# Rearranging the hidden-state transposes over the PSUM banks and splitting the first MLP up-product into token quarters

A Trainium2 kernel in raw Bass, reviewed for correctness before it was run.

## The reference

~~~python
import jax, jax.numpy as jnp
from jax import lax
import numpy as np
D_MODEL = 1024
BATCH = 1
SEQ = 1024
DEPTH = 1
HEAD_DIM = 64
NSA_HEADS = 8
NSA_KV = 2
SWA_HEADS = 8
SWA_KV = 2
SWA_WINDOW = 128
NSA_CMP_LEN = 32
NSA_CMP_STRIDE = 16
NSA_CMP_HIDDEN = 4 * HEAD_DIM
NSA_SEL_LEN = 64
NSA_TOP_N = 16
NSA_WINDOW = 512
BLOCK_Q = 128
SEL_Q_BLOCK = 64
D_FF = 4 * D_MODEL
LN_EPS = 1e-5
NEG_INF = -1e30
FORCE_SCORE = 1e9
NSA_Q = NSA_HEADS * HEAD_DIM
NSA_KVW = NSA_KV * HEAD_DIM
SWA_Q = SWA_HEADS * HEAD_DIM
SWA_KVW = SWA_KV * HEAD_DIM
IN_SIZES = (NSA_Q, NSA_KVW, NSA_KVW, NSA_KVW, NSA_KVW, NSA_KVW, NSA_KVW, 3 * NSA_HEADS, SWA_Q, SWA_KVW, SWA_KVW, D_MODEL, D_MODEL)
IN_COLS = sum(IN_SIZES)
kernel_name = "nsa_swa_sink_hybrid_deepnorm"
def split_offsets():
    offs, acc = [], 0
    for s in IN_SIZES[:-1]:
        acc += s
        offs.append(acc)
    return offs
def layer_norm(x, g, b):
    xf = x.astype(jnp.float32)
    mu = jnp.mean(xf, -1, keepdims=True)
    var = jnp.mean(jnp.square(xf - mu), -1, keepdims=True)
    y = (xf - mu) * lax.rsqrt(var + LN_EPS)
    return (y * g.astype(jnp.float32) + b.astype(jnp.float32)).astype(x.dtype)
def alibi_slopes(n):
    return jnp.exp2(-8.0 * jnp.arange(1, n + 1, dtype=jnp.float32) / n)
def banded_attention(q, k, v, slopes, window, sinks=None):
    B, S, H, dh = q.shape
    G = k.shape[2]
    R = H // G
    nb = S // BLOCK_Q
    nprev = window // BLOCK_Q
    pad = nprev * BLOCK_Q
    def band(z):
        zp = jnp.pad(z, ((0, 0), (pad, 0), (0, 0), (0, 0))).reshape(B, nb + nprev, BLOCK_Q, G, dh)
        return jnp.concatenate([zp[:, i:i + nb] for i in range(nprev + 1)], axis=2)
    kb, vb = band(k), band(v)
    qb = q.reshape(B, nb, BLOCK_Q, G, R, dh)
    scores = jnp.einsum('bnqgrd,bnkgd->bgrnqk', qb, kb).astype(jnp.float32) * (dh ** -0.5)
    blk = jnp.arange(nb)[:, None] * BLOCK_Q
    t = blk + jnp.arange(BLOCK_Q)[None, :]
    s = blk - pad + jnp.arange((nprev + 1) * BLOCK_Q)[None, :]
    dist = t[:, :, None] - s[:, None, :]
    valid = (dist >= 0) & (dist < window) & (s[:, None, :] >= 0)
    scores = scores - slopes.reshape(G, R, 1, 1, 1) * dist
    scores = jnp.where(valid, scores, NEG_INF)
    if sinks is not None:
        sink = jnp.broadcast_to(sinks.astype(jnp.float32).reshape(1, G, R, 1, 1, 1), scores.shape[:-1] + (1,))
        probs = jax.nn.softmax(jnp.concatenate([scores, sink], -1), -1)[..., :-1]
    else:
        probs = jax.nn.softmax(scores, -1)
    out = jnp.einsum('bgrnqk,bnkgd->bnqgrd', probs.astype(v.dtype), vb)
    return out.reshape(B, S, G, R, dh)
def compress_blocks(blocks, pos, w1, w2):
    h = jax.nn.gelu(jnp.einsum('bclgd,ldf->bcgf', blocks + pos[:, None, :], w1))
    return jnp.einsum('bcgf,fd->bcgd', h, w2)
def selection_overlap(n_c, n_sel):
    ci = jnp.arange(n_c)[:, None] * NSA_CMP_STRIDE
    sj = jnp.arange(n_sel)[None, :] * NSA_SEL_LEN
    ov = jnp.minimum(ci + NSA_CMP_LEN, sj + NSA_SEL_LEN) - jnp.maximum(ci, sj)
    return jnp.clip(ov, 0, None).astype(jnp.float32) / NSA_CMP_LEN
def selected_attention(q, k, v, sel, slopes):
    B, S, G, R, dh = q.shape
    k_top = sel.shape[-1]
    nq = S // SEL_Q_BLOCK
    n_keys = k_top * NSA_SEL_LEN
    k_t = k.transpose(0, 2, 1, 3)
    v_t = v.transpose(0, 2, 1, 3)
    bi = jnp.arange(B)[:, None, None]
    gi = jnp.arange(G)[None, :, None]
    offs = jnp.arange(NSA_SEL_LEN)
    scale = dh ** -0.5
    def one_block(args):
        qb, ib, tb = args
        pos = (ib[..., None] * NSA_SEL_LEN + offs).reshape(B, G, -1)
        kg = k_t[bi, gi, pos].reshape(B, G, SEL_Q_BLOCK, n_keys, dh)
        vg = v_t[bi, gi, pos].reshape(B, G, SEL_Q_BLOCK, n_keys, dh)
        sc = jnp.einsum('bqgrd,bgqnd->bgrqn', qb, kg).astype(jnp.float32) * scale
        dist = tb[:, None] - pos.reshape(B, G, 1, SEL_Q_BLOCK, n_keys)
        sc = sc - slopes.reshape(1, G, R, 1, 1) * dist
        p = jax.nn.softmax(jnp.where(dist >= 0, sc, NEG_INF), -1)
        return jnp.einsum('bgrqn,bgqnd->bqgrd', p.astype(vg.dtype), vg)
    qs = q.reshape(B, nq, SEL_Q_BLOCK, G, R, dh).transpose(1, 0, 2, 3, 4, 5)
    ids = sel.reshape(B, G, nq, SEL_Q_BLOCK, k_top).transpose(2, 0, 1, 3, 4)
    ts = jnp.arange(S).reshape(nq, SEL_Q_BLOCK)
    out = lax.map(one_block, (qs, ids, ts))
    return out.transpose(1, 0, 2, 3, 4, 5).reshape(B, S, G, R, dh)
def nsa_attention(q, kc, vc, ks, vs, kw, vw, gates, slopes, pos_k, w1k, w2k, pos_v, w1v, w2v):
    B, S, G, R, dh = q.shape
    scale = dh ** -0.5
    n_c = (S - NSA_CMP_LEN) // NSA_CMP_STRIDE + 1
    n_sel = S // NSA_SEL_LEN
    k_top = min(NSA_TOP_N, n_sel)
    t = jnp.arange(S)
    idx = jnp.arange(n_c)[:, None] * NSA_CMP_STRIDE + jnp.arange(NSA_CMP_LEN)[None, :]
    k_cmp = compress_blocks(kc[:, idx], pos_k, w1k, w2k)
    v_cmp = compress_blocks(vc[:, idx], pos_v, w1v, w2v)
    sc = jnp.einsum('bsgrd,bcgd->bgrsc', q, k_cmp).astype(jnp.float32) * scale
    blk_end = jnp.arange(n_c) * NSA_CMP_STRIDE + NSA_CMP_LEN - 1
    c_valid = blk_end[None, :] <= t[:, None]
    has_block = (t >= NSA_CMP_LEN - 1).astype(jnp.float32)[:, None]
    p_cmp = jax.nn.softmax(jnp.where(c_valid, sc, NEG_INF), -1) * has_block
    o_cmp = jnp.einsum('bgrsc,bcgd->bsgrd', p_cmp.astype(v_cmp.dtype), v_cmp)
    imp = jnp.einsum('bgrsc,cj->bgsj', p_cmp, selection_overlap(n_c, n_sel))
    j = jnp.arange(n_sel)[None, :]
    cur = (t // NSA_SEL_LEN)[:, None]
    forced = (j == 0) | (j == cur) | (j == cur - 1)
    causal = j * NSA_SEL_LEN <= t[:, None]
    imp = jnp.where(forced, FORCE_SCORE, jnp.where(causal, imp, -FORCE_SCORE))
    _, sel = lax.top_k(imp, k_top)
    o_slc = selected_attention(q, ks, vs, sel, slopes)
    o_win = banded_attention(q.reshape(B, S, G * R, dh), kw, vw, slopes, NSA_WINDOW)
    g = jax.nn.sigmoid(gates.astype(jnp.float32)).astype(q.dtype).reshape(B, S, G, R, 3)
    return g[..., 0:1] * o_cmp + g[..., 1:2] * o_slc + g[..., 2:3] * o_win
def hybrid_mixer(u, w_in, pos_k, w1k, w2k, pos_v, w1v, w2v, sinks, w_branch_a, w_branch_b, w_out):
    B, S, _ = u.shape
    q_a, kc, vc, ks, vs, kw, vw, g_a, q_b, k_b, v_b, gate_a, gate_b = jnp.split(u @ w_in, split_offsets(), axis=-1)
    def heads(z, n):
        return z.reshape(B, S, n, HEAD_DIM)
    slopes = alibi_slopes(SWA_HEADS + NSA_HEADS)
    o_a = nsa_attention(q_a.reshape(B, S, NSA_KV, NSA_HEADS // NSA_KV, HEAD_DIM),
                        heads(kc, NSA_KV), heads(vc, NSA_KV), heads(ks, NSA_KV), heads(vs, NSA_KV),
                        heads(kw, NSA_KV), heads(vw, NSA_KV), g_a, slopes[SWA_HEADS:],
                        pos_k, w1k, w2k, pos_v, w1v, w2v)
    o_b = banded_attention(heads(q_b, SWA_HEADS), heads(k_b, SWA_KV), heads(v_b, SWA_KV),
                           slopes[:SWA_HEADS], SWA_WINDOW, sinks)
    y_a = o_a.reshape(B, S, NSA_Q) @ w_branch_a
    y_b = o_b.reshape(B, S, SWA_Q) @ w_branch_b
    merged = jax.nn.sigmoid(gate_a) * y_a + jax.nn.sigmoid(gate_b) * y_b
    return merged @ w_out
def setup_inputs(seed: int = 0) -> dict:
    key = jax.random.key(seed)
    ks = jax.random.split(key, 18)
    beta = (8.0 * DEPTH) ** -0.25
    def nrm(k, shape, scale):
        return jax.random.normal(k, shape, jnp.float32) * scale
    return {
        "x": nrm(ks[0], (BATCH, SEQ, D_MODEL), 1.0),
        "w_in": nrm(ks[1], (DEPTH, D_MODEL, IN_COLS), D_MODEL ** -0.5),
        "cmp_pos_k": nrm(ks[2], (DEPTH, NSA_CMP_LEN, HEAD_DIM), 0.02),
        "cmp_w1_k": nrm(ks[3], (DEPTH, NSA_CMP_LEN, HEAD_DIM, NSA_CMP_HIDDEN), (NSA_CMP_LEN * HEAD_DIM) ** -0.5),
        "cmp_w2_k": nrm(ks[4], (DEPTH, NSA_CMP_HIDDEN, HEAD_DIM), NSA_CMP_HIDDEN ** -0.5),
        "cmp_pos_v": nrm(ks[5], (DEPTH, NSA_CMP_LEN, HEAD_DIM), 0.02),
        "cmp_w1_v": nrm(ks[6], (DEPTH, NSA_CMP_LEN, HEAD_DIM, NSA_CMP_HIDDEN), (NSA_CMP_LEN * HEAD_DIM) ** -0.5),
        "cmp_w2_v": nrm(ks[7], (DEPTH, NSA_CMP_HIDDEN, HEAD_DIM), NSA_CMP_HIDDEN ** -0.5),
        "sink_logits": nrm(ks[8], (DEPTH, SWA_HEADS), 0.5),
        "w_branch_a": nrm(ks[9], (DEPTH, NSA_Q, D_MODEL), beta * NSA_Q ** -0.5),
        "w_branch_b": nrm(ks[10], (DEPTH, SWA_Q, D_MODEL), beta * SWA_Q ** -0.5),
        "w_out": nrm(ks[11], (DEPTH, D_MODEL, D_MODEL), beta * D_MODEL ** -0.5),
        "ln1_g": 1.0 + nrm(ks[12], (DEPTH, D_MODEL), 0.02),
        "ln1_b": nrm(ks[13], (DEPTH, D_MODEL), 0.02),
        "w_up": nrm(ks[14], (DEPTH, D_MODEL, D_FF), D_MODEL ** -0.5),
        "w_down": nrm(ks[15], (DEPTH, D_FF, D_MODEL), beta * D_FF ** -0.5),
        "ln2_g": 1.0 + nrm(ks[16], (DEPTH, D_MODEL), 0.02),
        "ln2_b": nrm(ks[17], (DEPTH, D_MODEL), 0.02),
    }
def reference(x, w_in, cmp_pos_k, cmp_w1_k, cmp_w2_k, cmp_pos_v, cmp_w1_v, cmp_w2_v, sink_logits,
              w_branch_a, w_branch_b, w_out, ln1_g, ln1_b, w_up, w_down, ln2_g, ln2_b):
    alpha = (2.0 * DEPTH) ** 0.25
    h = x
    for l in range(DEPTH):
        mix = hybrid_mixer(h, w_in[l], cmp_pos_k[l], cmp_w1_k[l], cmp_w2_k[l], cmp_pos_v[l], cmp_w1_v[l],
                           cmp_w2_v[l], sink_logits[l], w_branch_a[l], w_branch_b[l], w_out[l])
        h = layer_norm(alpha * h + mix, ln1_g[l], ln1_b[l])
        ff = jnp.square(jax.nn.relu(h @ w_up[l])) @ w_down[l]
        h = layer_norm(alpha * h + ff, ln2_g[l], ln2_b[l])
    return h
_drawn_inputs = setup_inputs
def setup_inputs(seed=0):
    import zlib
    import numpy as np
    out = dict(_drawn_inputs(seed))
    spreads = {}
    factors = {'cmp_pos_k': 8.0,
     'cmp_w1_k': 8.0,
     'cmp_w2_k': 7.933,
     'cmp_pos_v': 8.0,
     'cmp_w1_v': 3.642,
     'sink_logits': 8.0,
     'ln1_g': 2.774,
     'ln2_g': 8.172,
     'ln2_b': 8.219,
     'ln1_b': 6.667}
    for name, (base, spread) in spreads.items():
        noise = np.random.default_rng([zlib.crc32(name.encode()), seed]).standard_normal(out[name].shape)
        drawn = base * np.exp(spread * noise) if base else spread * noise
        out[name] = __import__('jax').numpy.asarray(drawn.astype(out[name].dtype))
    for name, factor in factors.items():
        out[name] = (out[name] * factor).astype(out[name].dtype)
    return out
~~~

## The kernel before

This version passed the check below.

Parts that the change does not touch are left out, as marked.

~~~python
from contextlib import ExitStack
import numpy as np
import concourse.bass as bass
from concourse import mybir
F32 = mybir.dt.float32
F32R = mybir.dt.float32r
ALU = mybir.AluOpType
ACT = mybir.ActivationFunctionType
P = 128
SEQ = 1024
D_MODEL = 1024
HEAD_DIM = 64
HEADS = 8
KV = 2
R = HEADS // KV
CMP_LEN = 32
CMP_STRIDE = 16
CMP_HIDDEN = 4 * HEAD_DIM
SWA_WINDOW = 128
NSA_WINDOW = 512
D_FF = 4 * D_MODEL
LN_EPS = 1e-5
MASKED = 2.0 ** 100
ALPHA = 2.0 ** 0.25
QB = SEQ // P
KT = D_MODEL // P
HALF = 512
CB = 64
CT = CMP_LEN * HEAD_DIM // P
BRANCHES = 3
CHUNK = 2
CHUNKS = D_FF // (CHUNK * P)
KVW = KV * HEAD_DIM
COL_QA = 0
COL_KC = HEADS * HEAD_DIM
COL_VC = COL_KC + KVW
COL_KS = COL_VC + KVW
COL_VS = COL_KS + KVW
COL_KW = COL_VS + KVW
COL_VW = COL_KW + KVW
COL_GA = COL_VW + KVW
COL_QB = COL_GA + BRANCHES * HEADS
COL_KB = COL_QB + HEADS * HEAD_DIM
COL_VB = COL_KB + KVW
COL_GATE_A = COL_VB + KVW
COL_GATE_B = COL_GATE_A + D_MODEL
SLOPES = [2.0 ** (-8.0 * (i + 1) / (2 * HEADS)) for i in range(2 * HEADS)]
GATES = 2 * D_MODEL // P
TURNS = {"swa": 1, "nsa": 3}
PT_RING = 4
EAGER = {"sums": 0.14, "stage_high": -0.22}
HANDOVER = 0.15
GELU_IN = (2.0 / np.pi) ** 0.5
# ... lines 54 to 96 left out
def attention_orders(units, mixer, q_free, score_free, block_free):
# ... lines 98 to 150 left out
    while any(len(ends[kind]) < len(work[kind]) for kind in work):
        ready = []
        for engine, kinds in engines.items():
            for rank, kind in enumerate(kinds):
# ... lines 155 to 158 left out
                if all(len(ends[k]) >= count for k, count in need.items()):
                    start = max([free[engine]] + [ends[k][count - 1] + HANDOVER for k, count in need.items() if count > 0])
                    ready.append((start - EAGER.get(kind, 0.0), rank, engine, kind, n, start))
        _, _, engine, kind, n, start = min(ready)
        u, i = work[kind][n]
# ... lines 164 to 167 left out
def layer(nc, x, w_in, pos_k, w1_k, w2_k, pos_v, w1_v, w2_v, sinks, w_branch_a, w_branch_b, w_out,
# ... lines 169 to 174 left out
    def sem(name):
        return ctx.enter_context(nc.semaphore(name))
# ... lines 177 to 195 left out
    wd_last_lo = [sb(f"wd_last_lo{i}", 50 + 4 * i, [P, D_MODEL], F32R) for i in range(2)]
    xh = sb("xh", 58, [P, KT, SEQ], F32R)
    xl = sb("xl", 90, [P, KT, SEQ], F32R)
    t_slc = sb("t_slc", 58, [P, SEQ + P])
    t_win = sb("t_win", 205, [P, NSA_WINDOW + P])
# ... lines 201 to 215 left out
    wo_lo = sb("wo_lo", 90, [P, KT, D_MODEL], F32R)
    hh = sb("hh", 58, [P, KT, SEQ], F32R)
    hl = sb("hl", 90, [P, KT, SEQ], F32R)
    kcs = [sb(f"kcs{i}", 122 + 4 * i, [P, SEQ]) for i in range(2 * KV)]
    cx = [sb(f"cx{i}", 138 + 8 * i, [P, CT, KV, CB]) for i in range(2)]
# ... lines 221 to 233 left out
    sg = [sb(f"sg{i}", 170 + 8 * i, [P, 2, SEQ]) for i in range(2)]
    acc = sb("acc", 122, [P, QB, D_MODEL])
    mst_hi = [sb(f"mst_hi{i}", 154 + 4 * i, [P, KT, P], F32R) for i in range(2)]
    mst_lo = [sb(f"mst_lo{i}", 162 + 4 * i, [P, KT, P], F32R) for i in range(2)]
    relu = [sb(f"relu{i}", 154 + 4 * i, [P, SEQ]) for i in range(2)]
    usq = [sb(f"usq{i}", 162 + 4 * i, [P, SEQ]) for i in range(2)]
    row_raw = [sb(f"row_raw{i}", 170 + 4 * i, [P, D_MODEL]) for i in range(2)]
    ln_g = sb("ln_g", 178, [P, D_MODEL])
    ln_b = sb("ln_b", 182, [P, D_MODEL])
    wd_hi = [sb(f"wd_hi{i}", 186 + 4 * i, [P, D_MODEL], F32R) for i in range(2)]
    x_raw = [sb(f"x_raw{i}", 194 + 4 * i, [P, D_MODEL]) for i in range(2)]
    x_first = x_raw + [sb(f"x_first{i}", 170 + 4 * i, [P, D_MODEL]) for i in range(2)]
    g_in = sb("g_in", 194, [P, 2 * 2 * P])
    g_t = sb("g_t", 196, [P, 2 * 2 * P])
    g_u = sb("g_u", 198, [P, 2 * 2 * P])
    g_out = sb("g_out", 200, [P, 2, 2, KV, CB])
    vT = sb("vT", 194, [P, SEQ])
    gaT = sb("gaT", 198, [P, SEQ])
    wd_lo = [sb(f"wd_lo{i}", 194 + 4 * i, [P, D_MODEL], F32R) for i in range(2)]
    k_hi["cmp"] = sb("k_hi_cmp", 202, [P, KV, CB], F32R)
    k_lo["cmp"] = sb("k_lo_cmp", 202.5, [P, KV, CB], F32R)
    v_hl["cmp"] = sb("v_hl_cmp", 203, [P, 1, KV, 2 * HEAD_DIM], F32R)
    gate = sb("gate", 204, [P, QB, BRANCHES * HEADS])
    wo_raw = sb("wo_raw", 202, [P, D_MODEL])
    gates_dram = nc.dram_tensor("gates", [2, KT, P, SEQ], F32, kind="Internal").ap()
    sums2 = sb("sums2", 202, [P, QB, 2])
    mv2 = sb("mv2", 202.125, [P, QB, 2])
    rstd2 = sb("rstd2", 202.25, [P, QB, 3])
    squares = sb("squares", 203, [P, D_MODEL])
    ps = ctx.enter_context(nc.psum_tensor("ps", [P, 8, HALF], F32))
    def wide(bank):
        return ps[:, bank:bank + 2, :].rearrange("p a b -> p (a b)")
    def score_row(part):
        first, banks = score_bank[part]
        return ps[:, first:first + banks, :].rearrange("p a b -> p (a b)")
    def tiles(bank):
        return ps[:, bank:bank + 2, :].rearrange("p a (b c) -> p (a b) c", c=P)
    SCORE_BANKS = {"swa": (4, 5), "nsa": (0, 1, 2, 3)}
    TURN_BANKS = {"swa": (6,), "nsa": (4, 5, 6)}
    OUT_BANK = 7
    HIDDEN_BANK, SMALL_BANK = 6, 7
    POS_BANK = 3
    H_BANK = (4, 6, 0, 2, 4, 6, 4, 6)
    Y_BANK = ((0, 2), (4, 6))
    const_ready = sem("const_ready")
    window_masks_ready = sem("window_masks_ready")
    masks_ready = sem("masks_ready")
    pool_step = sem("pool_step")
    small_in = sem("small_in")
    sinks_in = sem("sinks_in")
    cmp_w_in = sem("cmp_w_in")
    x_in = [sem(f"x_in{i}") for i in range(4)]
    x_turned = [sem(f"x_turned{i}") for i in range(2)]
    xh_ready = [sem(f"xh_ready{i}") for i in range(2)]
    xl_ready = [sem(f"xl_ready{i}") for i in range(2)]
    w_loaded = [sem(f"w_loaded{i}") for i in range(2)]
    w_hi_ready = [sem(f"w_hi_ready{i}") for i in range(2)]
    w_lo_ready = [sem(f"w_lo_ready{i}") for i in range(2)]
    product_done = [sem(f"product_done{i}") for i in range(2)]
    product_taken = [sem(f"product_taken{i}") for i in range(2)]
    pos_turned = sem("pos_turned")
    pos_ready = sem("pos_ready")
    kc_ready = sem("kc_ready")
    vc_ready = sem("vc_ready")
    cx_ready = sem("cx_ready")
    hidden_done = sem("hidden_done")
    hidden_copied = sem("hidden_copied")
    tanh_done = sem("tanh_done")
    gelu_step = sem("gelu_step")
    gelu_ready = sem("gelu_ready")
    cmp_done = sem("cmp_done")
    cmp_hi_ready = sem("cmp_hi_ready")
    cmp_lo_ready = sem("cmp_lo_ready")
    kv_hi_ready = sem("kv_hi_ready")
    kv_lo_ready = sem("kv_lo_ready")
    v_turned = sem("v_turned")
    v_hi_ready = sem("v_hi_ready")
    v_lo_ready = sem("v_lo_ready")
    gate_ready = sem("gate_ready")
    gate_fixed = sem("gate_fixed")
    consts_done = sem("consts_done")
    q_hi_ready = sem("q_hi_ready")
    q_lo_ready = sem("q_lo_ready")
    scores_done = sem("scores_done")
    row_max = sem("row_max")
# ... lines 319 to 354 left out
    xres_in = [sem(f"xres_in{i}") for i in range(2)]
    z_ready = [sem(f"z_ready{i}") for i in range(2)]
    ln_step = sem("ln_step")
    var_ready = sem("var_ready")
# ... lines 359 to 373 left out
    hh_ready = sem("hh_ready")
    hl_ready = sem("hl_ready")
    residual_ready = sem("residual_ready")
    relu_ready = [sem(f"relu_ready{i}") for i in range(2)]
# ... lines 378 to 385 left out
    for u in units:
        u["buffer"] = {"swa": f"swa{u['step'] % 2}", "slc": "slc", "wc": "wc"}[u["kind"]]
        before = last_unit_of.get(u["buffer"])
        u["buffer_free"] = before["block0"] + len(before["blocks"]) if before else 0
        last_unit_of[u["buffer"]] = u
    parts_of = [sum(len(u["parts"]) for u in units if u["step"] <= step) for step in range(STEPS)]
# ... lines 392 to 406 left out
    SWA_STEPS = sum(u["kind"] == "swa" for u in units)
    SWA_BLOCKS = sum(len(u["blocks"]) for u in units if u["kind"] == "swa")
    SWA_SEGS = sum(len(u["segs"]) for u in units if u["kind"] == "swa")
# ... lines 410 to 424 left out
    W_COLS = ([COL_QB, COL_QB + P, COL_KB, COL_VB, COL_QB + 2 * P, COL_QB + 3 * P]
              + [col + j * P for j in range(KT) for col in (COL_GATE_A, COL_GATE_B)]
              + [COL_KC, COL_VC] + [COL_QA + j * P for j in range(4)] + [COL_KS, COL_VS, COL_KW, COL_VW, COL_GA])
    GATE_USE = 3
    NSA_USE = GATE_USE + KT
    UP_USE = ((len(W_COLS) + 1) // 2, len(W_COLS) // 2)
    def wait_taken(engine, slot, uses):
        if GATE_USE < uses <= NSA_USE:
            engine.wait_ge(gate_copied[slot], uses - GATE_USE)
        elif uses > 0:
            engine.wait_ge(product_taken[slot], uses if uses <= GATE_USE else uses - KT)
    SHIFTED_BY_POOL = QB - 1
    def columns(w, col):
# ... lines 438 to 544 left out
    def _(pool):
# ... lines 546 to 566 left out
        def place_sinks(u):
            at_least(pool, probs_turned, u["buffer_free"])
            keys = u["parts"][0][0]["keys"]
            pool.tensor_copy(probs(u)[:, :, keys], sink_neg[:, R * u["g"]:R * (u["g"] + 1)]).then_inc(sinks_placed, 1)
        def scale_probs(u, part):
            pool.wait_ge(scale_ready, u["part0"] + part + 1)
            for s in u["parts"][part]:
                row = probs(u)[:, s["r"], s["at"]:s["at"] + s["keys"]]
# ... lines 575 to 589 left out
        for kind in range(2):
            for g in range(KV):
                seq = kcs[2 * kind + g][:, :].rearrange("p (c t two) -> p two t c", t=CT // 2, two=2)
                for late in range(2):
                    rows = slice(late * CT // 2, (late + 1) * CT // 2)
                    pos = posT[:, kind * CT + late * CT // 2:kind * CT + (late + 1) * CT // 2]
                    pool.tensor_tensor(cx[kind][:, rows, g, 0:CB - 1], seq[:, 0, :, late:late + CB - 1],
                                       pos.unsqueeze(2).to_broadcast([P, CT // 2, CB - 1]),
                                       ALU.add).then_inc(cx_ready, 1)
        pool.wait_ge(product_done[0], UP_USE[0])
        pool.iota(t_slc[:, :], [[-1, SEQ + P]], base=SEQ, channel_multiplier=1,
                  allow_small_or_imprecise_dtypes=True).then_inc(masks_ready, 1)
# ... lines 602 to 638 left out
    def _(act):
        def split_x(n, slot, tile):
            act.wait_ge(x_turned[slot], n + 1)
            act.activation(xh[:, :, bass.ds(tile * P, P)], tiles(4 + 2 * slot), ACT.Copy).then_inc(xh_ready[slot], 1)
        def split_w(slot, n):
            act.wait_ge(w_loaded[slot], (n + 1) * 16)
# ... lines 645 to 650 left out
        def keys_high(what, slot, n):
            act.wait_ge(product_done[slot], n + 1)
            for g in range(KV):
                rows = slice(g * HEAD_DIM, (g + 1) * HEAD_DIM)
# ... lines 655 to 662 left out
        def product_out(dst, slot, n):
            act.wait_ge(product_done[slot], n + 1)
            act.activation(dst, wide(2 * slot), ACT.Copy).then_inc(product_taken[slot], 1)
        split_w(0, 1)
        product_out(qb_[:, 0, :], 0, 0)
# ... lines 668 to 676 left out
        def stage_queries(u):
            step = u["step"]
            at_least(act, scores_done, q_free[step])
            for r in range(R):
                rows = slice((r % 2) * HEAD_DIM, (r % 2 + 1) * HEAD_DIM)
                act.activation(q_st[mixer(u)][step % 2][rows, r, :],
                               heads_out(u)[rows, 2 * u["g"] + r // 2, u["qb"] * P:(u["qb"] + 1) * P],
                               ACT.Copy, scale=query_scale(u, r)).then_inc(q_hi_ready, 1)
        def exps(u, part):
            p, m = probs(u), mixer(u)
            for s in u["parts"][part]:
# ... lines 688 to 713 left out
        def gate_out(b):
            side, j = b % 2, b // 2
            act.wait_ge(product_done[side], GATE_USE + j + 1)
            at_least(act, gate_stored[side], 16 * j)
            act.activation(gate_raw[side][:, :], wide(2 * side), ACT.Copy).then_inc(gate_copied[side], 1)
        def attention(m):
            for n, (what, u, i) in enumerate(orders[m]["act"]):
# ... lines 721 to 739 left out
        act.wait_ge(o_ready, 2 * SWA_STEPS)
        act.wait_ge(product_done[0], NSA_USE + 1)
        for g in range(KV):
            rows = slice(g * HEAD_DIM, (g + 1) * HEAD_DIM)
            act.activation(kcs[g][0:HEAD_DIM, :], wide(0)[rows, :], ACT.Copy).then_inc(kc_ready, 1)
            act.activation(kcs[g][HEAD_DIM:P, 0:SEQ - 1], wide(0)[rows, 1:SEQ],
                           ACT.Copy).then_inc(kc_ready if g == 0 else product_taken[0], 1)
        split_w(1, NSA_USE + 1)
        for i in range(2):
# ... lines 749 to 751 left out
        act.wait_ge(hidden_done, 1)
        act.activation(g_in[:, :], ps[:, HIDDEN_BANK, :], ACT.Copy).then_inc(hidden_copied, 1)
        act.wait_ge(gelu_step, 3)
        act.activation(g_u[:, :], g_t[:, :], ACT.Tanh, scale=float(GELU_IN)).then_inc(tanh_done, 1)
# ... lines 756 to 770 left out
        product_out(vT[:, :], 1, NSA_USE + 4)
        act.wait_ge(product_done[1], UP_USE[1])
        branch_high(1, 0)
        product_out(gaT[:, :], 0, NSA_USE + 5)
        values_high("win", 2)
        act.wait_ge(product_done[0], UP_USE[0])
        attention("nsa")
        def merge(i, more):
# ... lines 779 to 820 left out
        for t in range(QB):
            act.wait_ge(h_turned, t + 1)
            act.activation(hh[:, :, t * P:(t + 1) * P], tiles(H_BANK[t]), ACT.Copy).then_inc(hh_ready, 1)
        def relu_out(slot, c):
            act.wait_ge(product_done[slot], c + (UP_USE[slot] + 1))
            at_least(act, usq_ready[slot], c)
            act.activation(relu[slot][:, :], wide(2 * slot), ACT.Relu).then_inc(relu_ready[slot], 1)
        def hidden_high(slot, c, parity):
            act.wait_ge(usq_ready[slot], c + 1)
# ... lines 830 to 856 left out
        for slot in range(CHUNK):
            act.wait_ge(row_loaded[slot], CHUNKS * 16)
            act.wait_ge(product_done[slot], UP_USE[slot] + CHUNKS)
            act.activation(wd_last_hi[slot][:, :], row_raw[slot][:, :], ACT.Copy).then_inc(row_hi_ready[slot], 1)
        def deviation2(t):
# ... lines 862 to 877 left out
    def _(dve):
# ... lines 879 to 891 left out
        dve.wait_ge(pos_turned, 1)
        dve.tensor_copy(posT[:, :], ps[:, POS_BANK, 0:2 * CT]).then_inc(pos_ready, 1)
        def keys_low(what, slot, number):
            dve.wait_ge(kv_hi_ready, 4 * number + 4)
            for g in range(KV):
                rows = slice(g * HEAD_DIM, (g + 1) * HEAD_DIM)
                for to in range(2):
                    last = dve.tensor_tensor(k_lo[what][to * HEAD_DIM:(to + 1) * HEAD_DIM, g, :], wide(2 * slot)[rows, :],
                                             k_hi[what][rows, g, :], ALU.subtract)
                    last.then_inc(product_taken[slot] if g and to else kv_lo_ready, 1)
        def values_low(what, number):
            dve.wait_ge(v_hi_ready, 2 * number + 2)
# ... lines 904 to 906 left out
        def product_out(dst, slot, n):
            dve.wait_ge(product_done[slot], n + 1)
            dve.tensor_copy(dst, wide(2 * slot)).then_inc(product_taken[slot], 1)
        split_w(0, 1)
        dve.wait_ge(sinks_in, 16)
# ... lines 912 to 922 left out
        def stage_queries(u):
            step = u["step"]
            for r in range(R):
# ... lines 926 to 928 left out
                dve.scalar_tensor_tensor(
# ... lines 930 to 932 left out
                    op0=ALU.mult, op1=ALU.subtract).then_inc(q_lo_ready, 1)
        def maxima(u, part):
            p = probs(u)
            at_least(dve, probs_turned, u["buffer_free"])
            dve.wait_ge(scores_done, u["part0"] + part + 1)
            row = score_row(u["part0"] + part)
            for s in u["parts"][part]:
                c, h = s["column"], R * u["g"] + s["r"]
                start = sink_neg[:, h:h + 1] if u["kind"] == "swa" else 3e38
                dve.tensor_tensor_reduce(out=p[:, s["r"], s["at"]:s["at"] + s["keys"]],
                                         in0=row[:, s["score0"]:s["score0"] + s["keys"]],
                                         in1=table(u, s), scale=slope(u, s), scalar=start, op0=ALU.add, op1=ALU.min,
                                         accum_out=m_neg[mixer(u)][:, u["number"] % 2, c:c + 1]).then_inc(row_max, 1)
        def one_over_sums(u, part):
            n, segs = u["number"] % 2, u["parts"][part]
            dve.wait_ge(exp_done, segs[-1]["number"] + 1)
# ... lines 949 to 992 left out
        split_w(0, NSA_USE + 1)
        dve.wait_ge(product_done[1], NSA_USE + 1)
        for g in range(KV):
            rows = slice(g * HEAD_DIM, (g + 1) * HEAD_DIM)
            dve.tensor_copy(kcs[KV + g][0:HEAD_DIM, :], wide(2)[rows, :]).then_inc(vc_ready, 1)
            dve.tensor_copy(kcs[KV + g][HEAD_DIM:P, 0:SEQ - 1],
                            wide(2)[rows, 1:SEQ]).then_inc(vc_ready if g == 0 else product_taken[1], 1)
        split_w(1, NSA_USE + 1)
        for i in range(2):
# ... lines 1002 to 1052 left out
        for half in range(2):
            dve.wait_ge(oa_hi_ready, half + 1)
            rows = slice(2 * half, 2 * half + 2)
            dve.tensor_tensor(oal[:, rows, :], qa[:, rows, :], oah[:, rows, :], ALU.subtract).then_inc(oa_lo_ready, 1)
# ... lines 1057 to 1059 left out
        merge(KT // 2 - 1, False)
        def split_row(slot, n, lo, hi):
            dve.wait_ge(row_hi_ready[slot], n + 1)
            dve.tensor_tensor(lo, row_raw[slot][:, :], hi, ALU.subtract).then_inc(row_lo_ready[slot], 1)
        def stage_merged(slot, n, tile):
            dve.wait_ge(mst_hi_ready[slot], n + 1)
            dve.tensor_tensor(mst_lo[slot][:, :, :], merged[:, :, bass.ds(tile * P, P)], mst_hi[slot][:, :, :],
                              ALU.subtract).then_inc(mst_lo_ready[slot], 1)
        STEPS_OF_NORM = 3
        def norm(t, slot, count):
            for half in range(2):
                dve.bn_stats(bn[:, slot, half, :], acc[:, t, half * HALF:(half + 1) * HALF]).then_inc(ln_step, 1)
            dve.wait_ge(ln_step, count * STEPS_OF_NORM + 2)
            dve.bn_aggr(mv[:, slot, :], bn[:, slot, :, :].rearrange("p a b -> p (a b)")).then_inc(var_ready, 1)
# ... lines 1074 to 1078 left out
        def add_residual(slot, n, t):
            dve.wait_ge(xres_in[slot], (n + 1) * 16)
            dve.wait_ge(mix_done[slot], n + 1)
            dve.scalar_tensor_tensor(out=acc[:, t, :], in0=x_raw[slot][:, :], scalar=ALPHA, in1=wide(2 * slot),
                                     op0=ALU.mult, op1=ALU.add).then_inc(z_ready[slot], 1)
            dve.wait_ge(z_ready[slot], n + 1)
        dve.wait_ge(gated[1], KT)
        dve.tensor_tensor(merged[:, KT - 1, :], sg[1][:, 0, :], sg[1][:, 1, :], ALU.add).then_inc(merged_ready, 1)
# ... lines 1087 to 1100 left out
        for t in range(QB):
            dve.wait_ge(hh_ready, t + 1)
            dve.tensor_tensor(hl[:, :, t * P:(t + 1) * P], tiles(H_BANK[t]), hh[:, :, t * P:(t + 1) * P],
                              ALU.subtract).then_inc(hl_ready, 1)
        def hidden_low(slot, c, parity):
            dve.wait_ge(uh_ready[slot], c + 1)
            dve.tensor_tensor(ul[parity][:, slot, :], usq[slot][:, :], uh[parity][:, slot, :],
                              ALU.subtract).then_inc(ul_ready[slot], 1)
        def add_down(c, q):
            dve.wait_ge(down_done, c * 16 + (q + 1))
            cols = acc[:, q // 2, (q % 2) * HALF:(q % 2 + 1) * HALF]
            dve.tensor_tensor(cols, cols, ps[:, 4 + q % 4, :], ALU.add).then_inc(down_added, 1)
        def mlp_step(c, parity, ups, splits):
            for slot in range(CHUNK):
# ... lines 1115 to 1138 left out
        def add_last(q):
            dve.wait_ge(down_done, (CHUNKS - 1) * 16 + (q + 1))
            cols = acc[:, q // 2, (q % 2) * HALF:(q % 2 + 1) * HALF]
            dve.tensor_tensor_reduce(out=cols, in0=ps[:, 4 + q % 4, :], in1=cols, scale=1.0, scalar=0.0,
                                     op0=ALU.add, op1=ALU.add,
                                     accum_out=sums2[:, q // 2, q % 2:q % 2 + 1]).then_inc(down_added, 1)
# ... lines 1145 to 1151 left out
            dve.wait_ge(rstd2_step, t + 1)
            dve.tensor_scalar(rstd2[:, t, 2:3], mv2[:, t, 0:1], rstd2[:, t, 1:2], 1.0,
                              ALU.mult, ALU.mult).then_inc(shift_ready, 1)
        def scale_rows(t):
            dve.wait_ge(normed2, t + 1)
            dve.tensor_tensor(acc[:, t, :], acc[:, t, :], ln_g[:, :], ALU.mult).then_inc(scaled2, 1)
        def shift_rows(t):
            dve.wait_ge(scaled2, t + 1)
            dve.tensor_tensor(acc[:, t, :], acc[:, t, :], ln_b[:, :], ALU.add).then_inc(late_out_ready, 1)
        dve.wait_ge(ln_in, 64)
        for t in range(QB):
            add_last(2 * t)
            add_last(2 * t + 1)
            if t >= 1:
                scale_and_shift(t - 1)
            minus_mean(t)
            if t >= 2:
                scale_rows(t - 2)
        scale_and_shift(QB - 1)
        scale_rows(QB - 2)
        scale_rows(QB - 1)
        shift_rows(QB - 1)
    @block.tensor
    def _(pe):
        def turn_x(t):
            pe.wait_ge(x_in[t % 4], 16 * (t // 4 + 1))
            at_least(pe, xl_ready[t % 2], t // 2)
            for k in range(KT):
                last = pe.transpose(tiles(4 + 2 * (t % 2))[:, k, :], x_first[t % 4][:, k * P:(k + 1) * P], ident[:, :])
            last.then_inc(x_turned[t % 2], 1)
        def product_piece(slot, n, k, hi, lo, taken):
            if k == 0:
                pe.wait_ge(w_lo_ready[slot], n + 1)
                if taken:
                    wait_taken(pe, slot, taken)
            for p, (w, a) in enumerate(((w_hi, hi), (w_hi, lo), (w_lo, hi))):
                for half in range(2):
                    last = pe.matmul(ps[:, 2 * slot + half, :], w[slot][:, k, :],
                                     a[:, k, half * HALF:(half + 1) * HALF],
                                     start=(k == 0 and p == 0), stop=(k == KT - 1 and p == 2))
            if k == KT - 1:
                last.then_inc(product_done[slot], 1)
        def half_product(slot, half, tiles_of_k, hi, lo):
            for k in tiles_of_k:
                for p, (w, a) in enumerate(((w_hi, hi), (w_hi, lo), (w_lo, hi))):
                    last = pe.matmul(ps[:, 2 * slot + half, :], w[slot][:, k, :], a[:, k, half * HALF:(half + 1) * HALF],
                                     start=(k == 0 and p == 0), stop=(k == KT - 1 and p == 2))
            return last
        def product(slot, n, hi, lo, taken):
            for k in range(KT):
                product_piece(slot, n, k, hi, lo, taken)
        def project(slot, n):
            product(slot, n, xh, xl, n)
        pe.wait_ge(const_ready, 1)
        for t in range(4):
            turn_x(t)
        pe.wait_ge(small_in, 32)
        pe.transpose(ps[:, POS_BANK, 0:2 * CT], pos_nat[:, :], ident[0:2 * CT, 0:2 * CT]).then_inc(pos_turned, 1)
        for slot in range(2):
            pe.wait_ge(xl_ready[slot], 2)
        for slot in range(2):
            pe.wait_ge(w_lo_ready[slot], 1)
            for part in range(2):
                turn_x(4 + 2 * slot + part)
                half_product(slot, 0, range(part * KT // 2, (part + 1) * KT // 2), xh, xl)
        for slot in range(2):
            pe.wait_ge(xl_ready[slot], QB // 2)
        pe.wait_ge(pos_ready, 1)
        for slot in range(2):
            half_product(slot, 1, range(KT), xh, xl).then_inc(product_done[slot], 1)
        project(0, 1)
        project(1, 1)
        project(0, 2)
        def turn_values(src, number, slot, n):
            wait_taken(pe, slot, n + 1)
            at_least(pe, v_lo_ready, 2 * number)
            for k in range(QB):
                last = pe.transpose(tiles(4)[:, k, :], src[:, k * P:(k + 1) * P], ident[:, :])
            last.then_inc(v_turned, 1)
        turn_values(vT, 0, 1, 1)
        project(1, 2)
        def in_banks(start, count):
            edges = [start] + [e for e in (HALF, 2 * HALF) if start < e < start + count] + [start + count]
            return [(a - start, b - a) for a, b in zip(edges, edges[1:])]
        def scores(u, part):
            number = u["part0"] + part
            row = score_row(number)
            pe.wait_ge(q_lo_ready, R * (u["step"] + 1))
            at_least(pe, row_max, scores_free[number][1])
            for s in u["parts"][part]:
                for c, n in in_banks(s["score0"], s["keys"]):
                    for k in (k_hi, k_lo):
                        last = pe.matmul(row[:, s["score0"] + c:s["score0"] + c + n],
                                         q_st[mixer(u)][u["step"] % 2][:, s["r"], :],
                                         k[s["what"]][:, u["g"], s["key0"] + c:s["key0"] + c + n],
                                         start=(k is k_hi), stop=(k is k_lo))
            last.then_inc(scores_done, 1)
        def turn_probs(u, i):
            t = u["block0"] + i
            what, _, at = u["blocks"][i]
            rows = CB if what == "cmp" else P
            pe.wait_ge(probs_ready, u["seg0"] + len(u["segs"]))
            if t == SWA_BLOCKS:
                pe.wait_ge(v_lo_ready, 6)
                pe.wait_ge(gate_ready, 1)
            at_least(pe, pt_lo_ready, t + 1 - TURNS[mixer(u)])
            for r in range(R):
                last = pe.transpose(ps[0:rows, turn_bank(u, t), r * P:(r + 1) * P], probs(u)[:, r, at:at + rows],
                                    ident[:, :])
            last.then_inc(probs_turned, 1)
        def weigh_values(u, i):
            t = u["block0"] + i
            what, kb, _ = u["blocks"][i]
            rows = CB if what == "cmp" else P
            pe.wait_ge(pt_lo_ready, t + 1)
            first = u["first_of_step"] and i == 0
# ... lines 1268 to 1270 left out
            for n, pt in enumerate((pt_hi, pt_lo)):
                last = pe.matmul(ps[:, OUT_BANK, :], v_hl[what][0:rows, kb, u["g"], :],
                                 pt[mixer(u)][t % PT_RING][0:rows, :, :].rearrange("p r q -> p (r q)"),
                                 start=(first and n == 0), stop=(last_block and n == 1))
            last.then_inc(values_done, 1)
        def attention(m):
            for what, u, i in orders[m]["pe"]:
                if what == "scores":
                    scores(u, i)
                elif what == "turn":
                    turn_probs(u, i)
                elif what == "weigh":
                    weigh_values(u, i)
                else:
                    b, k = divmod(i, KT)
                    n = GATE_USE + b // 2
                    product_piece(b % 2, n, k, xh, xl, n)
        pe.wait_ge(kv_lo_ready, 3)
        pe.wait_ge(v_lo_ready, 2)
# ... lines 1290 to 1299 left out
        for kind in range(2):
            for f in range(2):
                col = (2 * kind + f) * P
                for t in range(CT):
                    last = pe.matmul(ps[:, HIDDEN_BANK, col:col + P], cw1[kind][:, t, f * P:(f + 1) * P],
                                     cx[kind][:, t, :, :].rearrange("p g c -> p (g c)"),
                                     start=(t == 0), stop=(t == CT - 1))
        last.then_inc(hidden_done, 1)
        project(0, NSA_USE + 3)
        pe.wait_ge(gelu_ready, 1)
        for f in range(2):
            pe.matmul(ps[:, SMALL_BANK, 0:P], cw2k[:, f, :, :].rearrange("p a d -> p (a d)"),
                      g_out[:, 0, f, :, :].rearrange("p g c -> p (g c)"), start=(f == 0), stop=(f == 1))
        for g in range(KV):
            for f in range(2):
                last = pe.matmul(ps[0:CB, SMALL_BANK, P + g * HEAD_DIM:P + (g + 1) * HEAD_DIM],
                                 g_out[:, 1, f, g, :], cw2v[:, f, :], start=(f == 0), stop=(f == 1))
        last.then_inc(cmp_done, 1)
        project(1, NSA_USE + 3)
        project(0, NSA_USE + 4)
# ... lines 1320 to 1333 left out
        pe.wait_ge(ob_lo_late, 1)
        def merge(i):
            for slot in range(2):
                pe.wait_ge(wb_lo_ready[slot], i + 1)
                at_least(pe, gated[slot], i * 2)
                for side, hi, lo in ((1, obh, obl), (0, oah, oal)):
                    if side == 0 and slot == 0:
                        pe.wait_ge(oa_lo_ready, 2)
                    for k in range(4):
                        for p, (w, a) in enumerate(((w_hi, hi), (w_hi, lo), (w_lo, hi))):
                            for half in range(2):
                                last = pe.matmul(ps[:, Y_BANK[slot][side] + half, :], w[slot][:, 4 * side + k, :],
                                                 a[:, k, half * HALF:(half + 1) * HALF],
                                                 start=(k == 0 and p == 0), stop=(k == 3 and p == 2))
                    last.then_inc(y_done[side], 1)
        merge(0)
        with pe.Fori(1, KT // 2) as i:
            merge(i)
        def mix(n, slot, head_first=False):
            if head_first:
                pe.wait_ge(mst_head_lo, slot + 1)
            else:
                pe.wait_ge(mst_lo_ready[slot], n + 1)
            at_least(pe, z_ready[slot], n)
            for k in range(KT):
                if head_first and k == KT - 1:
                    pe.wait_ge(mst_lo_ready[slot], 1)
                for p, (a, w) in enumerate(((mst_hi, wo_hi), (mst_hi, wo_lo), (mst_lo, wo_hi))):
                    for half in range(2):
                        last = pe.matmul(ps[:, 2 * slot + half, :], a[slot][:, k, :],
                                         w[:, k, half * HALF:(half + 1) * HALF],
                                         start=(k == 0 and p == 0), stop=(k == KT - 1 and p == 2))
            last.then_inc(mix_done[slot], 1)
        pe.wait_ge(gated[0], KT)
        pe.wait_ge(wo_lo_ready, KT)
        mix(0, 0, True)
        mix(0, 1, True)
        with pe.Fori(1, QB // 2) as i:
            for slot in range(2):
                mix(i, slot)
        def turn_h(t):
            pe.wait_ge(ln_done, t + 1)
            if t >= 4:
                pe.wait_ge(hl_ready, t - 3 if t < 6 else t - 1)
            elif t >= 2:
                pe.wait_ge(z_ready[t - 2], QB // 2)
            for k in range(KT):
                last = pe.transpose(tiles(H_BANK[t])[:, k, :], acc[:, t, k * P:(k + 1) * P], ident[:, :])
            last.then_inc(h_turned, 1)
        for t in range(QB - 2):
            turn_h(t)
        def up(c):
            for slot in range(CHUNK):
                at_least(pe, relu_ready[slot], c)
                product(slot, c + UP_USE[slot], hh, hl, 0)
        def down(c, parity, wd_hi=wd_hi, wd_lo=wd_lo):
            for slot in range(CHUNK):
                pe.wait_ge(row_lo_ready[slot], c + 1)
                pe.wait_ge(ul_ready[slot], c + 2)
            for q in range(16):
                if q >= 4:
                    pe.wait_ge(down_added, c * 16 + (q - 3))
                else:
                    at_least(pe, down_added, c * 16 + (q - 3) if not isinstance(c, int) or c else 0)
                tile, half = q // 2, q % 2
                for f in range(CHUNK):
                    for p, (a, w) in enumerate(((uh, wd_hi), (uh, wd_lo), (ul, wd_hi))):
                        last = pe.matmul(ps[:, 4 + q % 4, :], a[parity][:, f, tile * P:(tile + 1) * P],
                                         w[f][:, half * HALF:(half + 1) * HALF],
                                         start=(f == 0 and p == 0), stop=(f == CHUNK - 1 and p == 2))
                last.then_inc(down_done, 1)
        pe.wait_ge(hl_ready, QB // 2)
        for slot in range(2):
            pe.wait_ge(w_lo_ready[slot], UP_USE[slot] + 1)
            half_product(slot, 0, range(KT), hh, hl)
            turn_h(QB - 2 + slot)
        pe.wait_ge(hl_ready, QB)
        for slot in range(2):
            half_product(slot, 1, range(KT), hh, hl).then_inc(product_done[slot], 1)
        up(1)
        down(0, 0)
        up(2)
        down(1, 1)
        with pe.Fori(1, CHUNKS // 2 - 1) as i:
            up(i * 2 + 1)
            down(i * 2, 0)
            up(i * 2 + 2)
            down(i * 2 + 1, 1)
        up(CHUNKS - 1)
        down(CHUNKS - 2, 0)
        down(CHUNKS - 1, 1, wd_last_hi, wd_last_lo)
    ctx.close()
_INS = ["x", "w_in", "cmp_pos_k", "cmp_w1_k", "cmp_w2_k", "cmp_pos_v", "cmp_w1_v", "cmp_w2_v", "sink_logits",
        "w_branch_a", "w_branch_b", "w_out", "ln1_g", "ln1_b", "w_up", "w_down", "ln2_g", "ln2_b"]
def kernel(**inputs):
    import concourse.bacc as bacc
    from concourse.bass_utils import run_bass_kernel_spmd
    nc = bacc.Bacc("TRN2", target_bir_lowering=False, num_devices=1)
    arrays = {f"in_{name}": np.ascontiguousarray(inputs[name]) for name in _INS}
    args = [nc.dram_tensor(name, a.shape, mybir.dt.from_np(a.dtype), kind="ExternalInput").ap()
            for name, a in arrays.items()]
    args.append(nc.dram_tensor("out_h", (1, SEQ, D_MODEL), F32, kind="ExternalOutput").ap())
    layer(nc, *args)
    return run_bass_kernel_spmd(nc, [arrays], core_ids=[0]).results[0]["out_h"]
~~~

## The change

After the first layer norm, the Tensor engine should start the MLP up-product as soon as two token tiles of the hidden state are split into high and low parts, rather than waiting for four. The transposes move off banks 0 and 1, so slot 0 of the product can run while later tiles are still being turned. The first chunk runs as eight pieces of 256 tokens over two slots, with the last three transposes placed between them. `half_product` becomes `part_product`, which takes a token slice; the opening projection uses it with the same halves as before.

~~~diff
--- before.py
+++ after.py
@@ -272,9 +272,9 @@
     TURN_BANKS = {"swa": (6,), "nsa": (4, 5, 6)}
     OUT_BANK = 7
     HIDDEN_BANK, SMALL_BANK = 6, 7
     POS_BANK = 3
-    H_BANK = (4, 6, 0, 2, 4, 6, 4, 6)
+    H_BANK = (4, 6, 2, 4, 6, 4, 6, 4)
     Y_BANK = ((0, 2), (4, 6))
     const_ready = sem("const_ready")
     window_masks_ready = sem("window_masks_ready")
     masks_ready = sem("masks_ready")
@@ -1190,12 +1190,12 @@
                                      a[:, k, half * HALF:(half + 1) * HALF],
                                      start=(k == 0 and p == 0), stop=(k == KT - 1 and p == 2))
             if k == KT - 1:
                 last.then_inc(product_done[slot], 1)
-        def half_product(slot, half, tiles_of_k, hi, lo):
+        def part_product(slot, tokens, tiles_of_k, hi, lo):
             for k in tiles_of_k:
                 for p, (w, a) in enumerate(((w_hi, hi), (w_hi, lo), (w_lo, hi))):
-                    last = pe.matmul(ps[:, 2 * slot + half, :], w[slot][:, k, :], a[:, k, half * HALF:(half + 1) * HALF],
+                    last = pe.matmul(wide(2 * slot)[:, tokens], w[slot][:, k, :], a[:, k, tokens],
                                      start=(k == 0 and p == 0), stop=(k == KT - 1 and p == 2))
             return last
         def product(slot, n, hi, lo, taken):
             for k in range(KT):
@@ -1212,14 +1212,14 @@
         for slot in range(2):
             pe.wait_ge(w_lo_ready[slot], 1)
             for part in range(2):
                 turn_x(4 + 2 * slot + part)
-                half_product(slot, 0, range(part * KT // 2, (part + 1) * KT // 2), xh, xl)
+                part_product(slot, slice(0, HALF), range(part * KT // 2, (part + 1) * KT // 2), xh, xl)
         for slot in range(2):
             pe.wait_ge(xl_ready[slot], QB // 2)
         pe.wait_ge(pos_ready, 1)
         for slot in range(2):
-            half_product(slot, 1, range(KT), xh, xl).then_inc(product_done[slot], 1)
+            part_product(slot, slice(HALF, SEQ), range(KT), xh, xl).then_inc(product_done[slot], 1)
         project(0, 1)
         project(1, 1)
         project(0, 2)
         def turn_values(src, number, slot, n):
@@ -1372,16 +1372,17 @@
             for slot in range(2):
                 mix(i, slot)
         def turn_h(t):
             pe.wait_ge(ln_done, t + 1)
-            if t >= 4:
-                pe.wait_ge(hl_ready, t - 3 if t < 6 else t - 1)
-            elif t >= 2:
-                pe.wait_ge(z_ready[t - 2], QB // 2)
+            before = [b for b in range(t) if H_BANK[b] == H_BANK[t]]
+            if before:
+                pe.wait_ge(hl_ready, before[-1] + 1)
+            elif t == 2:
+                pe.wait_ge(z_ready[1], QB // 2)
             for k in range(KT):
                 last = pe.transpose(tiles(H_BANK[t])[:, k, :], acc[:, t, k * P:(k + 1) * P], ident[:, :])
             last.then_inc(h_turned, 1)
-        for t in range(QB - 2):
+        for t in range(QB - 3):
             turn_h(t)
         def up(c):
             for slot in range(CHUNK):
                 at_least(pe, relu_ready[slot], c)
@@ -1401,16 +1402,19 @@
                         last = pe.matmul(ps[:, 4 + q % 4, :], a[parity][:, f, tile * P:(tile + 1) * P],
                                          w[f][:, half * HALF:(half + 1) * HALF],
                                          start=(f == 0 and p == 0), stop=(f == CHUNK - 1 and p == 2))
                 last.then_inc(down_done, 1)
-        pe.wait_ge(hl_ready, QB // 2)
         for slot in range(2):
             pe.wait_ge(w_lo_ready[slot], UP_USE[slot] + 1)
-            half_product(slot, 0, range(KT), hh, hl)
-            turn_h(QB - 2 + slot)
-        pe.wait_ge(hl_ready, QB)
-        for slot in range(2):
-            half_product(slot, 1, range(KT), hh, hl).then_inc(product_done[slot], 1)
+        pe.wait_ge(z_ready[0], QB // 2)
+        for turned, quarter, slot in ((2, 0, 0), (4, 1, 0), (4, 0, 1), (4, 1, 1), (6, 2, 0), (6, 2, 1), (8, 3, 0), (8, 3, 1)):
+            pe.wait_ge(hl_ready, turned)
+            last = part_product(slot, slice(quarter * 2 * P, (quarter + 1) * 2 * P), range(KT), hh, hl)
+            if quarter == 3:
+                last.then_inc(product_done[slot], 1)
+            t = {(0, 0): QB - 3, (1, 0): QB - 2, (0, 1): QB - 1}.get((quarter, slot))
+            if t:
+                turn_h(t)
         up(1)
         down(0, 0)
         up(2)
         down(1, 1)
~~~

## The check

The check is the build for the chip, then a run in the instruction-level simulator with its race detector on. The run must end, and the outputs must be finite and agree with the reference within bounds. The ways it can end:

A. it passes
B. a data race: two accesses to the same memory (SBUF, PSUM or DRAM) that nothing orders, a PSUM bank conflict among them
C. a semaphore race: a wait that different increments can meet, or an increment or clear that is not ordered with a wait and can change what the wait sees
D. deadlock or hang: instructions wait on each other for ever, whether the build finds the cycle, the simulator stops, or the run times out
E. NaN or inf turns up in an output or on the way
F. wrong values: finite, but they differ from the reference by more than the check allows
G. a read of memory that was never written or still holds another tile's data, or an access out of bounds
H. the build refuses the kernel: no space, an operand or instruction that the hardware rules do not allow, or a check of the builder such as low-precision accumulation
I. the chip stops the program with an error

## The review, before the run

The Tensor engine order after the change is `turn_h(0..4)`, then the pieces (quarter, slot): (0,0), T5, (1,0), T6, (0,1), T7, (1,1), (2,0), (2,1), (3,0), (3,1).

**Transpose banks.** `H_BANK = (4, 6, 2, 4, 6, 4, 6, 4)`, and each entry covers two banks.
- The wait `hl_ready, before[-1] + 1` gives: t=3 needs 1 (tile 0), t=4 needs 2 (tile 1), t=5 needs 4 (tile 3), t=6 needs 5 (tile 4), t=7 needs 6 (tile 5).
- `hl_ready` comes from the DVE subtract, which first waits `hh_ready, t + 1`. One count therefore covers both readers, ACT and DVE.
- t=2 takes banks 2 and 3, last read by `add_residual` on slot 1. `z_ready[1], QB // 2` is 4, and slot 1 has four residual adds.
- ACT and DVE index the same `H_BANK[t]`, and `h_turned` still rises in tile order.

**Product banks.**
- Slot 0 writes banks 0 and 1, which no transpose uses now. The new `pe.wait_ge(z_ready[0], QB // 2)` covers the last mix read.
- Slot 1 writes banks 2 and 3. Its first piece follows `hl_ready >= 4`, and tile 2 is released at 3.
- `down` later writes banks 4 to 7 with no wait for its first four pieces. `hl_ready >= 8` was already met before quarter 3, so the last reads of tiles 6 and 7 are finished.

**Written bits.** The Trainium skill's PSUM page says a starting matmul clears the bits, not the data, of its whole 2 KiB bank. Quarters 0 and 1 share a bank, so this is the place that deserves the least trust.
- `range(KT)` runs entirely inside each call. Quarter 0 has had all 24 matmuls before quarter 1 starts in that bank; quarters 2 and 3 behave alike in the next bank.
- No two open groups share a bank. The intervening transposes go only to banks 4 to 7.
- The prologue splits k over two calls, but only k=0 starts a group, and `turn_x` also stays in banks 4 to 7.

**Operands.**
- Quarter q reads tokens 256q to 256q+255, which are tiles 2q and 2q+1. The waits 2, 4, 6, 8 match.
- ACT may be writing later tiles of `hh` meanwhile, but in disjoint columns. The earlier version overlapped in the same way.

**Deadlock.**
- Each `hl_ready` target needs only tiles already turned: (0,0) needs 2 after five turns, (1,0) needs 4, T6 needs tile 4, T7 needs tile 5, quarter 2 needs six tiles, quarter 3 needs eight.
- Both `w_lo_ready` waits now stand ahead of T5. The visible ACT and DVE hidden-state loops contain no weight split, and the old order needed both slots' splits before T7. The splits must therefore precede those loops.
- Turns possible without any `hl_ready` fall from four to three. That matters only if code ahead of the ACT or DVE hidden-state loop waits for a fourth turn. Those lines are not shown, and such a wait would be odd. The normalisation otherwise depends on mixes, which are all issued earlier.

**Counts.** `product_done[slot]` rises once per slot, on the final matmul of quarter 3. That is also the last use of `w[slot]` for this chunk, so `relu_out` and the weight reload keep their thresholds. The dictionary holds 5, 6 and 7, so `if t:` drops no turn.

**Shapes.** `wide(2 * slot)[:, tokens]` is a contiguous run of 256 or 512 columns that never crosses a bank edge. The score code already slices a rearranged view for its matmul output. `hh[:, k, tokens]` has the same width.

**Rename.** Every visible call of `half_product` is changed. The unseen Tensor lines sit among attention and whole projections.

**Numerics.** Each output column gets the same three-product sum in the same k order, so the values should not change.

Chances: A 92%, B 2%, C 1%, D 2%, E 0.5%, F 1%, G 0.5%, H 1%, I 0%.

Forecast: A

## The result

The version passed the check.

## An earlier try

An earlier version of this change failed with a data race:

~~~text
PsumBankConflict: PSUM bank conflict (core 0): PE WRITE(ps) and the earlier Activation READ(ps) both use PSUM bank 0, partitions 0-31, and nothing orders them: the earlier instruction is Activation instruction #736 and engine PE is only synchronized with Activation instructions through #735. Two engines may not access one 2048-byte PSUM bank within the same 32-partition quadrant at the same time, reads included and whether or not their bytes overlap (here partitions 0-127 on Activation and 0-127 on PE): the bank is one single-ported RAM per partition and the hardware does not arbitrate. On trn2 the NEFF runs to completion and NRT reports TRAINIUM_NC_ERROR_TYPE_PSUM_COLLISION (NRT_EXEC_COMPLETED_WITH_ERR, code 1004), a colliding read can return corrupted data and a colliding Activation or DVE write is mostly dropped; measured for every pairing of a PE write, an Activation read or write and a DVE read or write in one block, clean across quadrants and across banks. Order the two with a semaphore wait, or put them on different banks. (neuron-cc's scheduler fences such pairs, in a pass concourse does not run; Tile serializes the accesses to each PSUM bank.)
[cut]
~~~

From that version to this one:

~~~diff
--- before.py
+++ after.py
@@ -267,19 +267,19 @@
         first, banks = score_bank[part]
         return ps[:, first:first + banks, :].rearrange("p a b -> p (a b)")
     def tiles(bank):
         return ps[:, bank:bank + 2, :].rearrange("p a (b c) -> p (a b) c", c=P)
     SCORE_BANKS = {"swa": (4, 5), "nsa": (0, 1, 2, 3)}
     TURN_BANKS = {"swa": (6,), "nsa": (4, 5, 6)}
     OUT_BANK = 7
     HIDDEN_BANK, SMALL_BANK = 6, 7
     POS_BANK = 3
-    H_BANK = (4, 6, 0, 2, 4, 6, 4, 6)
+    H_BANK = (4, 6, 2, 4, 6, 4, 6, 4)
     Y_BANK = ((0, 2), (4, 6))
     const_ready = sem("const_ready")
     window_masks_ready = sem("window_masks_ready")
     masks_ready = sem("masks_ready")
     pool_step = sem("pool_step")
     small_in = sem("small_in")
     sinks_in = sem("sinks_in")
     cmp_w_in = sem("cmp_w_in")
     x_in = [sem(f"x_in{i}") for i in range(4)]
@@ -1367,26 +1367,27 @@
         pe.wait_ge(gated[0], KT)
         pe.wait_ge(wo_lo_ready, KT)
         mix(0, 0, True)
         mix(0, 1, True)
         with pe.Fori(1, QB // 2) as i:
             for slot in range(2):
                 mix(i, slot)
         def turn_h(t):
             pe.wait_ge(ln_done, t + 1)
-            if t >= 4:
-                pe.wait_ge(hl_ready, t - 3 if t < 6 else t - 1)
-            elif t >= 2:
-                pe.wait_ge(z_ready[t - 2], QB // 2)
+            before = [b for b in range(t) if H_BANK[b] == H_BANK[t]]
+            if before:
+                pe.wait_ge(hl_ready, before[-1] + 1)
+            elif t == 2:
+                pe.wait_ge(z_ready[1], QB // 2)
             for k in range(KT):
                 last = pe.transpose(tiles(H_BANK[t])[:, k, :], acc[:, t, k * P:(k + 1) * P], ident[:, :])
             last.then_inc(h_turned, 1)
-        for t in range(QB - 2):
+        for t in range(QB - 3):
             turn_h(t)
         def up(c):
             for slot in range(CHUNK):
                 at_least(pe, relu_ready[slot], c)
                 product(slot, c + UP_USE[slot], hh, hl, 0)
         def down(c, parity, wd_hi=wd_hi, wd_lo=wd_lo):
             for slot in range(CHUNK):
                 pe.wait_ge(row_lo_ready[slot], c + 1)
                 pe.wait_ge(ul_ready[slot], c + 2)
@@ -1398,25 +1399,27 @@
                 tile, half = q // 2, q % 2
                 for f in range(CHUNK):
                     for p, (a, w) in enumerate(((uh, wd_hi), (uh, wd_lo), (ul, wd_hi))):
                         last = pe.matmul(ps[:, 4 + q % 4, :], a[parity][:, f, tile * P:(tile + 1) * P],
                                          w[f][:, half * HALF:(half + 1) * HALF],
                                          start=(f == 0 and p == 0), stop=(f == CHUNK - 1 and p == 2))
                 last.then_inc(down_done, 1)
         for slot in range(2):
             pe.wait_ge(w_lo_ready[slot], UP_USE[slot] + 1)
+        pe.wait_ge(z_ready[0], QB // 2)
         for turned, quarter, slot in ((2, 0, 0), (4, 1, 0), (4, 0, 1), (4, 1, 1), (6, 2, 0), (6, 2, 1), (8, 3, 0), (8, 3, 1)):
             pe.wait_ge(hl_ready, turned)
             last = part_product(slot, slice(quarter * 2 * P, (quarter + 1) * 2 * P), range(KT), hh, hl)
             if quarter == 3:
                 last.then_inc(product_done[slot], 1)
-            if (quarter, slot) in ((1, 0), (1, 1)):
-                turn_h(QB - 2 + slot)
+            t = {(0, 0): QB - 3, (1, 0): QB - 2, (0, 1): QB - 1}.get((quarter, slot))
+            if t:
+                turn_h(t)
         up(1)
         down(0, 0)
         up(2)
         down(1, 1)
         with pe.Fori(1, CHUNKS // 2 - 1) as i:
             up(i * 2 + 1)
             down(i * 2, 0)
             up(i * 2 + 2)
             down(i * 2 + 1, 1)
~~~

## Which parts matter

Each of these was run through the same check:

- the change without its part at lines 1376 to 1379 (from `if t >= 4:`) of the kernel before: failed with a data race ("PsumBankConflict: PSUM bank conflict (core 0): DVE READ(ps) and the earlier PE WRITE(ps) both use PSUM bank 2, partitions 0-31, and nothing orders them: the earlier instruction is PE instruction #4247 and engine DVE is only synchronized with PE instructions through #4227. Two engines may not access one 2048-byte PSUM bank within the same 32-partition quadrant at the same time, reads included and whether or not their bytes overlap (here partitions 0-127 on PE and 0-127 on DVE): the bank is one single-ported RAM per partition and the hardware does not arbi")

## Why

The change moves two kinds of PSUM writer, the `turn_h` transposes and the first up-product, to new places in bank and time. Each new write finds the last reader of its banks already waited for.

**Slot 0's product, banks 0 and 1.** In the earlier try `H_BANK[2]` was still 0. Six turns ran first, and the last, tile 5, waited only for `hl_ready` 2. The first piece, `(2, 0, 0)`, also waited for 2, which releases tiles 0 and 1. Tile 2 sat in banks 0 and 1 and is released at 3, so ACT's copy into `hh` could still be reading bank 0. The report names that pair of engines and that bank.

The present `H_BANK = (4, 6, 2, 4, 6, 4, 6, 4)` puts no tile in banks 0 and 1, so a wait of 2 is enough there. The kernel before was safe through `pe.wait_ge(hl_ready, QB // 2)`, which is 4 and covers tiles 2 and 3.

**Tile 2 in banks 2 and 3.** Their last reader is `add_residual` on slot 1, and `pe.wait_ge(z_ready[1], QB // 2)` orders the two. The run without the new waits supports this. The old formula gives tile 2 only `z_ready[0]`, and the check reported a DVE read against a PE write in bank 2.

The numbers fit that reading. If waits take no numbers and #4227 is the last mix matmul, two turns of eight transposes and four more reach #4247, the last write of tile 2 in bank 2. That numbering is an inference. The old formula is also short for tile 3 (no `hl_ready` wait, needs 1), tile 4 (1, needs 2) and tile 5 (2, needs 4). The report stops at bank 2, so those shortfalls were not run alone.

**Reused banks 4 to 7.** `pe.wait_ge(hl_ready, before[-1] + 1)` gives tiles 3 to 7 the counts 1, 2, 4, 5 and 6. `hl_ready` rises on the DVE subtract, which waits `hh_ready, t + 1`, so one count covers both readers.

**Slot 1's product.** `(4, 0, 1)` waits for 4, and tile 2 leaves bank 2 at 3. Tile 5's turn and `(4, 1, 0)`, both ahead of it, already wait for 4. With none of these counts of 4, nor tile 6's wait for 5, before it, a wait of 2 would leave tile 2's readers in bank 2 unordered (not run).

**Two quarters in one bank.** A starting matmul clears the written bits of the whole bank. Each `part_product` call for a quarter runs `range(KT)` to the end, so quarter 0 is complete before quarter 1 starts in that bank. Interleaving k between the two would make quarter 0 overwrite its partial sums (not run).

**Operands and progress.** Quarter q reads token tiles 2q and 2q+1, and the waits 2, 4, 6 and 8 match. Every such count needs only tiles turned earlier in PE order, so none of these `hl_ready` waits points forward.

**Not settled.** Whether `pe.wait_ge(z_ready[0], QB // 2)` is needed is not run alone. Tile 4's turn already requires `hl_ready` 2, and `add_residual` waits on its own completion. If its calls all precede the `hl` loop, the added wait repeats an existing order. Whether the new order is faster is not shown either.

## On a chip

The overlap now relied on, PE writing one pair of banks while ACT and DVE read another (banks 2 and 3 too, while the first piece writes bank 0), is one the Trainium skill's "PSUM — Partial Sum Buffer" page measured as clean on trn2, since the banks differ. That page also describes the whole-bank clearing of written bits on which the two quarters per bank depend. Any gain in time is left open: nothing shown times either version.

## The review in hindsight

The forecast was right. The step that decided it was the ledger of banks against counts: "slot 0 writes banks 0 and 1, which no transpose uses now", tile 2 tied to `z_ready[1]`, and the `hl_ready` targets worked out for tiles 3 to 7. The first two are the points on which the earlier try and the run with the old waits were reported to fail.

One ranking reads differently in hindsight. The review called the written bits "the place that deserves the least trust", though each call visibly runs its k loop to the end. Both failing runs were bank conflicts, so the waits set against the new `H_BANK` deserved at least as much care; the review's chances did put a data race, at 2%, above wrong values, at 1%. The old formula put beside the new table would have shown how tightly the two depend on each other.

## What to carry to other kernels

When a table of PSUM banks changes, recompute every wait that was written for the old table: for each write, name the last reader of that bank on every engine and the count that releases it. When a product is made to start earlier, check the banks it writes as well as the operands it reads; here a count that covered the operands did not cover another tile still being read in the output bank. When two accumulation groups that each begin with a start share a bank and a quadrant, finish one before the other starts, because the start clears the written bits of the whole bank in every quadrant it writes.
